# A change to a kernel

A Trainium2 kernel in Tile. Each change is traced through the code before it is run; then its result is given, and at the end why.

## The inputs

From the reference program:

~~~python
D_MODEL = 1024
BATCH = 1
SEQ = 2048
DEPTH = 1
MIX_WIDTH = D_MODEL
HG_HEADS = 4
HG_DK = 128
HG_DV = 128
HG_KEY_WIDTH = HG_HEADS * HG_DK
HG_VAL_WIDTH = HG_HEADS * HG_DV
HG_CHUNK = 64
ATT_HEADS = 8
ATT_KV_HEADS = 2
ATT_GROUP = ATT_HEADS // ATT_KV_HEADS
ATT_HD = 64
ATT_Q_WIDTH = ATT_HEADS * ATT_HD
ATT_KV_WIDTH = ATT_KV_HEADS * ATT_HD
WINDOW = 128
ATT_BLOCK = 128
HG_COLS = 2 * HG_KEY_WIDTH + 2 * HG_VAL_WIDTH
ATT_COLS = ATT_Q_WIDTH + 2 * ATT_KV_WIDTH
IN_COLS = HG_COLS + ATT_COLS
D_FF = 2816
CONV_W = 3
EPS = 1e-6
kernel_name = "hymba_hgrn2_swa_sink_convffn"
_drawn_inputs = setup_inputs
def setup_inputs(seed: int = 0) -> dict:
    key = jax.random.key(seed)
    ks = jax.random.split(key, 16)
    f32 = jnp.float32
    nrm = lambda k, shape, s: jax.random.normal(k, shape, f32) * s
    return {
        "x": jax.random.normal(ks[0], (BATCH, SEQ, D_MODEL), f32),
        "norm_mix_w": 1.0 + nrm(ks[1], (DEPTH, D_MODEL), 0.02),
        "w_in": nrm(ks[2], (DEPTH, D_MODEL, IN_COLS), D_MODEL ** -0.5),
        "b_attn": nrm(ks[3], (DEPTH, ATT_COLS), 0.02),
        "lb_logits": nrm(ks[4], (DEPTH + 1, HG_KEY_WIDTH), 0.1),
        "hg_norm_w": 1.0 + nrm(ks[5], (DEPTH, HG_DV), 0.02),
        "sinks": nrm(ks[6], (DEPTH, ATT_HEADS), 0.5),
        "w_out": nrm(ks[7], (DEPTH, MIX_WIDTH, D_MODEL), MIX_WIDTH ** -0.5),
        "norm_ffn_w": 1.0 + nrm(ks[8], (DEPTH, D_MODEL), 0.02),
        "w_gate": nrm(ks[9], (DEPTH, D_MODEL, D_FF), D_MODEL ** -0.5),
        "w_up": nrm(ks[10], (DEPTH, D_MODEL, D_FF), D_MODEL ** -0.5),
        "conv_w": nrm(ks[11], (DEPTH, CONV_W, D_FF), CONV_W ** -0.5),
        "conv_b": nrm(ks[12], (DEPTH, D_FF), 0.02),
        "w_down": nrm(ks[13], (DEPTH, D_FF, D_MODEL), D_FF ** -0.5),
        "final_norm_w": 1.0 + nrm(ks[14], (D_MODEL,), 0.02),
    }
def setup_inputs(seed=0):
    import zlib
    import numpy as np
    out = dict(_drawn_inputs(seed))
    spreads = {}
    factors = {'norm_mix_w': 2.805,
     'b_attn': 12.252,
     'hg_norm_w': 5.616,
     'sinks': 64.0,
     'norm_ffn_w': 4.266,
     'conv_b': 5.941,
     'final_norm_w': 23.56}
    for name, (base, spread) in spreads.items():
        noise = np.random.default_rng([zlib.crc32(name.encode()), seed]).standard_normal(out[name].shape)
        drawn = base * np.exp(spread * noise) if base else spread * noise
        out[name] = __import__('jax').numpy.asarray(drawn.astype(out[name].dtype))
    for name, factor in factors.items():
        out[name] = (out[name] * factor).astype(out[name].dtype)
    return out
~~~

## The kernel

This version passes the check below. Parts that the changes do not touch are left out, as marked.

~~~python
import math
from contextlib import ExitStack, contextmanager
import concourse.bass as bass
import concourse.tile as tile
from concourse import mybir
from concourse._compat import with_exitstack
F32 = mybir.dt.float32
F32R = mybir.dt.float32r
U32 = mybir.dt.uint32
I32 = mybir.dt.int32
AF = mybir.ActivationFunctionType
ALU = mybir.AluOpType
AX = mybir.AxisListType
PSUM = bass.MemoryType.PSUM
P = 128
D = 1024
KT = D // P
S = 2048
HALF = 1024
NH = S // HALF
TT = HALF // P
NB = HALF // 512
HG = 4
ATT_J = 4
HD = 64
FF = 2816
FT = FF // P
EPS = 1e-6
PIECES = [2, 2, 2, 2, 2, 1]
OPS = ["B11", "T1", "B21", "T2", "T3", "B22", "T4"]
QUADS = ["A11", "A12", "A21", "A22"]
PRODUCTS = [("P1", "A11", "B11"), ("P5", "S1", "T1"), ("P6", "S2", "T2"), ("P3", "S4", "B22"),
            ("P7", "S3", "T3"), ("P2", "A12", "B21"), ("P4", "A22", "T4")]
BEHIND = {1: {0: 1}, 2: {0: "pu", 2: "po", 5: "pot"}}
LEVELS = [1, 2, 4, 8, 16, 32, 64]
NEG = -1.0e30
UT = 7
RAW = 3
GB = 3
WARM = 12
TAIL_WARM = 7
LV = 4
ORDER = """
H0 A0 W0 H0 V0 G0 A0 H0 H0 A0 H0 H1 A0 H1 A1 G1 A1 H1 H1 A1 A1 H2 H1 H2 A2 G2 A2 H2 H2 A2 A2 H2 H3 A3 H3 H3 S A3 H3 A3 H3 A3
"""
SPLIT = (0, 4, 1, 5, 2, 6)
@with_exitstack
def hymba_layer(ctx: ExitStack, tc: tile.TileContext, a: dict, out: bass.AP):
    nc = tc.nc
    def pool(name, bufs=1, space=None, stack=ctx, **kw):
        if space is not None:
            kw["space"] = space
        return stack.enter_context(tc.tile_pool(name=name, bufs=bufs, **kw))
    cp = pool("const")
    xp = pool("x")
    wp = pool("w")
    hp = pool("h")
    sp = pool("small", bufs=2)
    sp.tile([P, 16], F32, name="pad", bufs=1)
# ... lines 60 to 62 left out
    atp = pool("atp", bufs=2, space=PSUM)
    spaces = {"mm": mmp, "hg": hgp, "at": atp}
    def ps(kind, name):
        return spaces[kind].tile([P, 512], F32, tag=kind, name=name)
    aux = ("hg", "at")
    def halves():
        return [(b, slice(b * 512, (b + 1) * 512)) for b in range(NB)]
    nmw = cp.tile([P, KT], F32, name="nmw")
    warm, eps = [t[:, i:i + 1] for t in [cp.tile([P, 2], F32, name="warm")] for i in range(2)]
    battn = cp.tile([P, 6], F32, name="battn")
    bq = cp.tile([P, ATT_J], F32, name="bq")
    hgw = cp.tile([P, 1], F32, name="hgw")
    lbm = cp.tile([P, HG], F32, name="lbm")
    nc.scalar.dma_start(nmw, a["norm_mix_w"])
    ones = cp.tile([P, P], F32, name="ones")
    nc.vector.memset(ones, 1.0)
    nc.gpsimd.memset(eps, EPS)
    ones_r = cp.tile([P, P], F32R, name="ones_r")
    nc.vector.memset(ones_r.bitcast(F32), 1.0)
    ident = cp.tile([P, P], F32, name="ident")
    nc.gpsimd.memset(ident, 1.0)
    nc.gpsimd.affine_select(out=ident, in_=ident, compare_op=ALU.is_equal, fill=0.0,
                            base=0, pattern=[[-1, P]], channel_multiplier=1)
    def without_use(bank, n, behind=None):
        with tc.issue_after(behind.ins) if behind else ExitStack():
            for _ in range(n):
                nc.tensor.matmul(bank[:, 0:P], ones, ones, start=True, stop=True)
    without_use(ps("at", "idle"), WARM)
    state = cp.tile([P, HG, P], F32, name="state")
    nc.vector.memset(state, 0.0)
    kc = cp.tile([P, 2, P], F32R, name="kcarry")
    vc = cp.tile([P, P], F32, name="vcarry")
    halo = cp.tile([P, FT, 2], F32, name="halo")
    nc.vector.memset(halo, 0.0)
    class C:
        pass
    marks = {}
    def constants():
        C.own = cp.tile([P, P], F32, name="own")
        C.ownT = cp.tile([P, P], F32, name="ownT")
        C.prevT = cp.tile([P, P], F32, name="prevT")
        for t, op, sgn in ((C.own, ALU.is_ge, 1), (C.ownT, ALU.is_ge, -1), (C.prevT, ALU.is_gt, 1)):
            nc.gpsimd.memset(t, 1.0)
            nc.gpsimd.affine_select(out=t, in_=t, compare_op=op, fill=0.0, base=0,
                                    pattern=[[-sgn, P]], channel_multiplier=sgn)
        C.lmask = {}
        for m in LEVELS[:5]:
            t = cp.tile([P, 64], F32, name=f"lmask{m}")
            nb = 64 // m
            nc.gpsimd.memset(t, 1.0)
            nc.gpsimd.affine_select(out=t, in_=t, compare_op=ALU.is_ge, fill=0.0, base=0,
                                    pattern=[[-2 * m, nb], [0, m]], channel_multiplier=1)
            nc.gpsimd.affine_select(out=t, in_=t, compare_op=ALU.is_ge, fill=0.0, base=m - 1,
                                    pattern=[[2 * m, nb], [0, m]], channel_multiplier=-1)
            C.lmask[m] = t
        C.battn, C.bq, C.hgw = battn, bq, hgw
        nc.sync.dma_start(battn, a["b_attn"])
        nc.vector.tensor_scalar(C.bq, battn[:, 0:ATT_J], 0.125, None, op0=ALU.mult)
        nc.sync.dma_start(C.hgw, a["hg_norm_w"])
        C.sinkb = cp.tile([P, ATT_J, 2], F32, name="sinkb")
        nc.sync.dma_start(C.sinkb.rearrange("p j k -> p (j k)"), a["sinks"].to_broadcast([P, 8]))
        C.nfw = cp.tile([P, KT], F32, name="nfw")
        nc.sync.dma_start(C.nfw, a["norm_ffn_w"])
        C.fnw = cp.tile([P, KT], F32, name="fnw")
        nc.sync.dma_start(C.fnw, a["final_norm_w"])
        C.cw = cp.tile([P, FT, 4], F32, name="cw")
        nc.sync.dma_start(C.cw, a["conv"])
        lbl = cp.tile([P, 2, HG], F32, name="lbl")
        nc.sync.dma_start(lbl, a["lb_logits"])
        nc.vector.tensor_tensor(lbm, lbl[:, 0], lbl[:, 1], op=ALU.max)
        lbe = cp.tile([P, 2, HG], F32, name="lbe")
        nc.vector.tensor_tensor(lbe, lbl, lbm.unsqueeze(1).to_broadcast([P, 2, HG]), op=ALU.subtract)
        nc.scalar.activation(lbe, lbe, AF.Exp)
        nc.vector.tensor_tensor(lbm, lbe[:, 0], lbe[:, 1], op=ALU.add)
        nc.vector.reciprocal(lbm, lbm)
        C.lb = cp.tile([P, HG], F32, name="lb")
        nc.vector.tensor_tensor(C.lb, lbe[:, 0], lbm, op=ALU.mult)
        C.omlb = cp.tile([P, HG], F32, name="omlb")
        nc.vector.tensor_scalar(C.omlb, C.lb, -1.0, 1.0, op0=ALU.mult, op1=ALU.add)
    def rsqrt(ss, n, scale, keep=None, table=False):
        ms = sp.tile([P, n], F32, tag=f"ms{n}", name="ms")
        nc.vector.tensor_scalar(ms, ss, -0.5 * scale, -0.5 * EPS, op0=ALU.mult, op1=ALU.add)
        y = sp.tile([P, n], F32, tag=f"y{n}{keep}", name="y")
# ... lines 146 to 151 left out
        t = sp.tile([P, n], F32, tag=f"t{n}", name="t")
# ... lines 153 to 157 left out
    def raw4(src):
        t = wp.tile([P, D], F32, tag="raw", name="raw", bufs=RAW)
        if src is not None:
            nc.sync.dma_start(t, src)
        return t
    def prep(src, slots=False):
        raw = raw4(src)
        hi, lo = [hp.tile([P, D], F32R, tag="m", name=f"w{t}", bufs=KT) if slots else
                  wp.tile([P, D], F32R, tag=t, name=f"w{t}", bufs=2) for t in ("hi", "lo")]
        nc.scalar.copy(hi, raw)
        nc.vector.tensor_tensor(lo, raw, hi.bitcast(F32), op=ALU.subtract)
        return hi, lo
    def unit(src, X, name, order=range(KT), kind="mm", then={}, behind={}, in_turn=False):
        hi, lo = src if isinstance(src, tuple) else prep(src)
        o = [ps(aux[b] if kind == "aux" else kind, f"{name}{b}") for b in range(NB)]
        order, mark = list(order), None
        for both in [[h] for h in halves()] if in_turn else [halves()]:
            for i, kt in enumerate(order):
                if i in then:
                    then[i]()
                wh, wl = hi[:, kt * P:(kt + 1) * P], lo[:, kt * P:(kt + 1) * P]
                xh, xl = X[kt]
                if i in behind:
                    mark = marks[behind[i]].ins
                with tc.issue_after(mark) if mark else ExitStack():
                    for w, x, f, l in ((wh, xh, kt == order[0], False), (wh, xl, False, False),
                                       (wl, xh, False, kt == order[-1])):
                        for b, bs in both:
                            marks["unit"] = nc.tensor.matmul(o[b], w, x[:, bs], start=f, stop=l)
        return o
    def new_x():
        return (xp.tile([P, HALF], F32R, tag="xh", name="XH", bufs=KT),
                xp.tile([P, HALF], F32R, tag="xl", name="XL", bufs=KT))
    def split(src, w=None, eng=None, dst=None):
        h, l = dst or new_x()
        if w is None:
            nc.scalar.copy(h, src)
            (eng or nc.vector).tensor_tensor(l, src, h.bitcast(F32), op=ALU.subtract)
        else:
            nc.scalar.activation(h, src, AF.Identity, scale=w)
            nc.vector.scalar_tensor_tensor(l, src, w, h.bitcast(F32), op0=ALU.mult, op1=ALU.subtract)
        return h, l
    class Stats:
        def __init__(self, acc, sq=None, k=0):
            self.acc, self.sq, self.k, self.last = acc, sq, k, None
        def halves(self):
            n = self.acc.shape[-1] // 2
            return [Stats(self.acc[:, i * n:(i + 1) * n], self.sq, self.k) for i in range(2)]
        def square(self, src):
            t = self.acc if self.k == 0 else self.sq()[:, 0:src.shape[-1]] if self.sq else src
            r = nc.scalar.activation(t, src, AF.Square)
            self.k += 1
            if self.k > 1:
                self.last = nc.vector.tensor_tensor(self.acc, self.acc, t, op=ALU.add)
            return r
        def add(self, src, apart=False):
            if apart:
                t = self.sq()[:, 0:src.shape[-1]]
                nc.scalar.activation(t, src, AF.Square)
                return t
            self.square(src)
            return self.last
        def inverse(self, keep, last=None):
            n = self.acc.shape[-1]
            nt = n // P
            st = ps("hg", "pst")
            for src in (self.acc, last):
                if src is not None:
                    for c in range(nt):
                        marks["pst"] = nc.tensor.matmul(st[:, c:c + 1], src[:, c * P:(c + 1) * P], ones[:, 0:1],
                                                        start=src is self.acc and (c == 0 or last is None),
                                                        stop=last is None or src is last,
                                                        skip_group_check=last is not None)
            if last is not None:
                without_use(ps("at", "idle"), TAIL_WARM, marks["pst"])
            rs = self.rs = rsqrt(st[:, 0:nt], nt, 1.0 / D, keep, last is not None)
            dg = self.acc
            return nc.vector.tensor_tensor(dg.rearrange("p (c t) -> p c t", t=P),
                                    ident.unsqueeze(1).to_broadcast([P, nt, P]),
                                    rs.unsqueeze(2).to_broadcast([P, nt, P]), op=ALU.mult)
        def column(self):
            n = self.acc.shape[-1]
            rs = self.rs = sp.tile([P, n // P], F32, tag="rs", name="rs")
            row = dp.tile([1, n], F32, name="row")
            nc.sync.dma_start(row, self.acc[0:1])
            nc.sync.dma_start(rs, row.rearrange("o (c t) -> (o t) c", t=P))
        def everywhere(self, part, kinds):
            n = self.acc.shape[-1]
            for b in range(n // 512):
                a = self.acc[:, b * 512:(b + 1) * 512]
                s = ps(kinds[b % 2], "psum")
                marks["psum"] = nc.tensor.matmul(s, ones, a, start=True, stop=True)
                y, t = part("y"), part("t")
                nc.scalar.activation(y, s, AF.Abs_reciprocal_sqrt, scale=1.0 / D, bias=eps)
                nc.vector.tensor_scalar(a, s, -0.5 / D, -0.5 * EPS, op0=ALU.mult, op1=ALU.add)
                nc.scalar.activation(t, y, AF.Square)
                nc.vector.tensor_tensor(t, t, a, op=ALU.mult)
                nc.vector.scalar_tensor_tensor(a, t, 1.5, y, op0=ALU.add, op1=ALU.mult)
        def spread(self, bank=None):
            n = self.acc.shape[-1]
            w = min(n, 512)
            for b in range(n // w):
                pb = ps(aux[b % 2 if bank is None else bank], "pinv")[:, 0:w]
                marks["pinv"] = nc.tensor.matmul(pb, ones, self.acc[:, b * w:(b + 1) * w], start=True, stop=True)
                if bank is not None:
                    return pb
                nc.scalar.copy(self.acc[:, b * w:(b + 1) * w], pb)
    def inv_tile():
        return xp.tile([P, HALF], F32, tag="inv", name="invb", bufs=1)
    def slot(name):
        return hp.tile([P, HALF], F32, tag="m", name=name, bufs=KT)
    def load(hf, X, stage):
        st = Stats(inv_tile())
        for kt in range(KT):
            x = stage()
            X.append(new_x())
            nc.sync.dma_start(x, a["xT"][kt, :, hf * HALF:(hf + 1) * HALF])
            split(x, nmw[:, kt:kt + 1], dst=X[kt])
            st.add(x)
            yield st
    def cut(h, l, src, c):
        r = nc.scalar.copy(h[:, c], src[:, c])
        nc.vector.tensor_tensor(l[:, c], src[:, c], h[:, c].bitcast(F32), op=ALU.subtract)
        return r
    def head(X):
        st = Stats(inv_tile())
        raw = [raw4(None) for _ in range(3)]
        W = [tuple(wp.tile([P, D], F32R, tag=t, name=f"w{t}", bufs=2) for t in ("hi", "lo")) for _ in range(2)]
# ... lines 286 to 301 left out
        def turn(f, *args):
            with tc.issue_after(on_act[-1].ins) if on_act else ExitStack():
                on_act.append(f(*args))
        def tile_of_x(kt):
            X.append(new_x())
            for c in [h for _, h in halves()] if kt == 0 else [slice(0, HALF)]:
                turn(split_w, xt[kt][:, c], nmw[:, kt:kt + 1], [t[:, c] for t in X[kt]])
        def split_w(src, w, dst):
            h, l = dst
            r = nc.scalar.activation(h, src, AF.Identity, scale=w)
            nc.vector.scalar_tensor_tensor(l, src, w, h.bitcast(F32), op0=ALU.mult, op1=ALU.subtract)
            return r
        def step(u, kt):
            hi, lo = [t[:, kt * P:(kt + 1) * P] for t in W[u]]
            xh, xl = X[kt]
            with tc.issue_after(on_pe[-1].ins) if on_pe else ExitStack():
                for w, x, f, l in ((hi, xh, kt == 0, False), (hi, xl, False, False), (lo, xh, False, kt == KT - 1)):
                    for b, bs in halves():
                        r = nc.tensor.matmul(o[u][b], w, x[:, bs], start=f, stop=l)
                on_pe.append(r)
# ... lines 322 to 339 left out
        F = tuple(hp.tile([P, D], F32R, tag="m", name=f"w{t}", bufs=KT) for t in ("hi", "lo"))
# ... lines 341 to 346 left out
        with tc.issue_after(on_pe[-1].ins):
            st.everywhere(lambda name: slot(name)[:, 0:512], aux)
            st.column()
        with tc.issue_after(marks["psum"].ins):
            f0 = unit(F, X, "f", kind="aux")
        return o, st.acc, st.rs, f0, summed
    def first_unit(X, i, then={}, kind="mm"):
        return unit(a["w_att"][ATT_J + i], X, "kv", kind=kind, then=then)
    def rows(kv):
        return slice(kv * HD, (kv + 1) * HD)
    def att_keys(hf, kv, invb, p):
        KS = p.tile([P, 2, P + HALF], F32R, name="KS")
        V = p.tile([P, 1 + TT, P], F32, name="V")
# ... lines 360 to 362 left out
        kT, vT = [p.tile([P, HALF], F32, tag="t4", name=n, bufs=2) for n in ("kT", "vT")]
        for jj, dst in ((ATT_J, kT), (ATT_J + 1, vT)):
            o = kv[jj - ATT_J]
            for b, bs in halves():
                nc.vector.tensor_tensor(dst[:, bs], o[b], invb[:, bs], op=ALU.mult)
                nc.scalar.activation(dst[:, bs], dst[:, bs], AF.Identity, bias=C.battn[:, jj:jj + 1])
        for kv in range(2):
            r, other = rows(kv), rows(1 - kv)
            nc.scalar.copy(KS[r, kv, P:], kT[r])
            nc.vector.tensor_tensor(KS[other, kv, P:], kT[r], KS[r, kv, P:].bitcast(F32), op=ALU.subtract)
        for b in range(NB):
            pv = ps("at", "pv")
            for i in range(4):
                t0 = (b * 4 + i) * P
                nc.tensor.transpose(pv[:, i * P:(i + 1) * P], vT[:, t0:t0 + P], ident)
            nc.scalar.copy(V[:, 1 + 4 * b:5 + 4 * b].rearrange("p a b -> p (a b)"), pv)
        if hf + 1 < NH:
            nc.vector.tensor_copy(kc, KS[:, :, HALF:HALF + P])
            nc.vector.tensor_copy(vc, V[:, TT])
        return KS, V
    def attend(hf, j, X, invb, KS, V, mix, p):
        o = unit(a["w_att"][j], X, "q")
        qT = slot(f"att{j}")
        for b, bs in halves():
            nc.vector.scalar_tensor_tensor(qT[:, bs], o[b], 0.125, invb[:, bs], op0=ALU.mult, op1=ALU.mult)
            nc.scalar.activation(qT[:, bs], qT[:, bs], AF.Identity, bias=C.bq[:, j:j + 1])
        yield
        scs = []
        for g in range(NB):
            sc = p.tile([P, 2, 4, P], F32, tag="sc", name="sc", bufs=2)
            gs = slice(g * 512, (g + 1) * 512)
            for kv in range(2):
                r, other = rows(kv), rows(1 - kv)
                qh, ql = [p.tile([P, 512], F32R, tag="pp", name=n, bufs=4) for n in ("qh", "ql")]
                nc.scalar.copy(qh[r], qT[r, gs])
                nc.scalar.copy(qh[other], qT[r, gs])
                nc.vector.tensor_tensor(ql[r], qT[r, gs], qh[r].bitcast(F32), op=ALU.subtract)
                nc.scalar.copy(ql[other], ql[r].bitcast(F32))
                for i0 in (0, 2):
                    pb = ps("at", "psc")
                    first = hf == 0 and g == 0 and i0 == 0
                    for i in range(2):
                        n = g * 4 + i0 + i
                        w0 = 1 if first and i == 0 else 0
                        o = pb[:, i * 256 + w0 * P:(i + 1) * 256]
                        ks = slice((n + w0) * P, (n + 2) * P)
                        for t, qx in enumerate((qh, ql)):
                            nc.tensor.matmul(o, qx[:, (i0 + i) * P:(i0 + i + 1) * P], KS[:, kv, ks],
                                             start=t == 0, stop=t == 1)
                    pv = pb.rearrange("p (i w k) -> p i w k", i=2, w=2)
                    dst = sc[:, kv, i0:i0 + 2]
                    if first:
                        nc.vector.memset(dst[:, 0], NEG)
                        nc.scalar.copy(dst[:, 1], pv[:, 1, 0])
                    else:
                        nc.scalar.copy(dst, pv[:, :, 0])
                    nc.vector.copy_predicated(
                        dst, C.own.bitcast(U32).unsqueeze(1).to_broadcast([P, 2, P]), pv[:, :, 1])
            m = p.tile([P, 2, 4], F32, tag="mx", name="m", bufs=2)
            nc.vector.tensor_reduce(m.rearrange("p a b -> p (a b)"),
                                    sc.rearrange("p a b c -> p (a b) c"), axis=AX.X, op=ALU.max)
            sk = C.sinkb[:, j].unsqueeze(2).to_broadcast([P, 2, 4])
            nc.vector.tensor_tensor(m, m, sk, op=ALU.max)
            es = p.tile([P, 2, 4], F32, tag="es", name="es", bufs=2)
            nc.vector.tensor_tensor(es, sk, m, op=ALU.subtract)
            nc.vector.tensor_scalar(m, m, -1.0, None, op0=ALU.mult)
            den = p.tile([P, 2, 4], F32, tag="den", name="den", bufs=2)
# ... lines 430 to 435 left out
            nc.vector.reciprocal(den, den)
            nc.vector.tensor_tensor(sc, sc, den.unsqueeze(3).to_broadcast([P, 2, 4, P]), op=ALU.mult)
            scs.append(sc)
        yield
        for g, sc in enumerate(scs):
            pm = []
            for kv in range(2):
                pm.append([p.tile([P, 4, P], F32, tag="pp", name=n, bufs=4) for n in ("po", "pp")])
                pt = ps("at", "ppt")
                for i in range(4):
                    nc.tensor.transpose(pt[:, i * P:(i + 1) * P], sc[:, kv, i], ident)
                ptv = pt.rearrange("p (i q) -> p i q", i=4)
                for dst, mk in zip(pm[kv], (C.ownT, C.prevT)):
                    nc.vector.tensor_tensor(dst, ptv, mk.unsqueeze(1).to_broadcast([P, 4, P]), op=ALU.mult)
            oT = ps("at", "poT")
            first = None
            for i in (3, 2, 1, 0):
                n = g * 4 + i
                noprev = hf == 0 and n == 0
                for prev in (0,) if noprev else (1, 0):
                    for kv in (1, 0):
                        r = rows(kv)
                        with tc.issue_after(first) if first else ExitStack():
                            mm = nc.tensor.matmul(oT[r, i * P:(i + 1) * P], V[:, n + 1 - prev, r], pm[kv][prev][:, i],
                                                  start=noprev or prev == 1, stop=prev == 0)
                        first = first or mm.ins
            gs = slice(g * 512, (g + 1) * 512)
            if j < ATT_J - 1:
                nc.scalar.copy(qT[:, gs], oT)
                mix[4 + j] = qT
            else:
                if g == 0:
                    mix[4 + j] = new_x()
                h, l = mix[4 + j]
                nc.scalar.copy(h[:, gs], oT)
                nc.vector.tensor_tensor(l[:, gs], oT, h[:, gs].bitcast(F32), op=ALU.subtract)
            yield
    def hgrn(hf, h, X, invb, vs, WG, mix, p, fu=None):
        fu = fu or unit(a["w_f"][h], X, "f")
        f = p.tile([P, HALF], F32, tag="f", name="f", bufs=1)
        for b, bs in halves():
            nc.vector.tensor_tensor(f[:, bs], fu[b], invb[:, bs], op=ALU.mult)
            nc.scalar.activation(f[:, bs], f[:, bs], AF.Sigmoid)
        qu = unit(a["w_q"][h], X, "hq")
        q = slot(f"hg{h}")
        for b, bs in halves():
            nc.vector.scalar_tensor_tensor(q[:, bs], qu[b], 128.0 ** -0.5, invb[:, bs], op0=ALU.mult, op1=ALU.mult)
        nc.vector.tensor_scalar(f, f, C.omlb[:, h:h + 1], C.lb[:, h:h + 1], op0=ALU.mult, op1=ALU.add)
        yield
        QK = p.tile([P, 2, HALF], F32, tag="QK", name="QK", bufs=1)
        Q, K = QK[:, 0], QK[:, 1]
        nc.vector.tensor_scalar(K, f, -1.0, 1.0, op0=ALU.mult, op1=ALU.add)
        nc.vector.tensor_tensor(Q, q, f, op=ALU.mult)
        ST = p.tile([P, TT, P], F32, tag="t4", name="ST", bufs=2)
        def summed_products(x, y):
            d = p.tile([P, 2, 512], F32, tag="G", name="dd", bufs=GB)[:, 0]
            both = p.tile([P, 2, 512], F32R, tag="G", name="dh", bufs=GB)
            hi, lo = both[:, 0], both[:, 1]
            nc.vector.tensor_tensor(d, x, y, op=ALU.mult)
            nc.scalar.copy(hi, d)
            nc.vector.tensor_tensor(lo, d, hi.bitcast(F32), op=ALU.subtract)
            o = ps("hg", "pdiag")
            nc.tensor.matmul(o, ones_r, hi, start=True, stop=False)
            marks[1] = nc.tensor.matmul(o, ones_r, lo, start=False, stop=True)
            return o
        for b, bs in halves():
            pd = summed_products(q[:, bs], K[:, bs])
            nc.vector.tensor_tensor(ST[:, 4 * b:4 * b + 4], pd.rearrange("p (i t) -> p i t", i=4),
                                    ident.unsqueeze(1).to_broadcast([P, 4, P]), op=ALU.mult)
        def gate():
            gu = unit(WG.get(h, a["w_g"][h]), X, "g")
            for b, bs in halves():
                nc.vector.tensor_tensor(q[:, bs], gu[b], invb[:, bs], op=ALU.mult)
                nc.scalar.activation(gu[b], q[:, bs], AF.Sigmoid)
                nc.vector.tensor_tensor(q[:, bs], q[:, bs], gu[b], op=ALU.mult)
        if h == HG - 1:
            gate()
            yield
        F, left = f, None
        R = TT // 2
        def place(m, pl):
            plv = pl.rearrange("p (r b c m) -> p r b c m", r=R, c=2, m=m)
            moved, odd = [p.tile([P, R, 64], F32, tag="lv", name=n, bufs=LV) for n in ("moved", "odd")]
            nc.scalar.copy(moved.rearrange("p r (b m) -> p r b m", m=m), plv[:, :, :, 1])
            nc.scalar.dma_start(odd[0:P - m], moved[m:P])
            STv = ST.rearrange("p (c r) (b w m) -> p c r b w m", c=2, w=2, m=m)
            mk = C.lmask[m].bitcast(U32).rearrange("p (b m) -> p b m", m=m)
            mk = mk.unsqueeze(1).to_broadcast([P, R, 64 // m, m])
            nc.vector.copy_predicated(STv[:, 0, :, :, 1], mk, plv[:, :, :, 0])
            r = slice(0, P - m)
            ov = odd[r].rearrange("p r (b m) -> p r b m", m=m)
            return lambda: nc.vector.copy_predicated(STv[r, 1, :, :, 1], mk[r], ov)
        for m in LEVELS:
            nb = HALF // (2 * m)
            nbc = 64 // m
            Fv = F.rearrange("p (b w) -> p b w", w=2)
            part, step = QK.ap[0], QK.ap[-1][0]
            own = bass.AP(QK.tensor, QK.offset + m * step, [part, [(HALF - m) * step, 2], [2 * m * step, nb], [step, m]])
            far = bass.AP(QK.tensor, QK.offset + m * step, [part, [(HALF - m) * step, 2], [2 * m * step, nb // 2],
                                                           [R * P * step, 2], [step, m]])
            if m > 1:
                G = p.tile([P, 2, HALF // 2], F32, tag="G", name="G", bufs=GB)
                nc.scalar.copy(G.rearrange("p t (b c m) -> p t b c m", c=2, m=m), far)
                pl = ps("hg", "plev")
                if m == 32:
                    for c in range(TT):
                        for b in range(2):
                            x = slice(c % R * P + b * 64 + c // R * m, c % R * P + b * 64 + c // R * m + m)
                            nc.tensor.matmul(pl[2 * b * m:2 * b * m + m, c * m:(c + 1) * m], G[:, 1, x], G[:, 0, x],
                                             start=True, stop=True)
                else:
                    for r in range(R):
                        x = slice(r * P, (r + 1) * P)
                        marks[m] = nc.tensor.matmul(pl[:, x], G[:, 1, x], G[:, 0, x], start=True, stop=True)
            else:
                pl = summed_products(Q.rearrange("p (b w) -> p b w", w=2)[:, :, 1], K.rearrange("p (b w) -> p b w", w=2)[:, :, 0])
            done = nc.vector.tensor_tensor(own, own, Fv.rearrange("p b w -> p w b").unsqueeze(3).to_broadcast([P, 2, nb, m]),
                                           op=ALU.mult)
            if left:
                with tc.issue_after(done.ins):
                    left()
                left = None
            if m < 64:
                nc.vector.tensor_tensor(Fv[:, :, 0], Fv[:, :, 0], Fv[:, :, 1], op=ALU.mult)
                F = Fv[:, :, 0]
            else:
                F = sp.tile([P, nb], F32, tag="F", name="F")
                nc.vector.tensor_tensor(F, Fv[:, :, 0], Fv[:, :, 1], op=ALU.mult)
            if m == 1:
                nc.vector.copy_predicated(ST.rearrange("p c (b w) -> p c b w", w=2)[:, :, :, 1],
                                          C.lmask[1].bitcast(U32).unsqueeze(1).to_broadcast([P, TT, 64]),
                                          pl.rearrange("p (c b) -> p c b", c=TT))
            elif m < 32:
                left = place(m, pl)
            elif m == 32:
                for s0 in range(0, P, 2 * m):
                    nc.scalar.copy(ST[s0:s0 + m, :, s0 + m:s0 + 2 * m],
                                   pl[s0:s0 + m, 0:TT * m].rearrange("p (c m) -> p c m", c=TT))
            else:
                for c in range(2):
                    nc.scalar.copy(ST[0:m, c * R:(c + 1) * R, m:],
                                   pl[c * m:(c + 1) * m].rearrange("p (r c m) -> p r c m", c=2, m=m)[:, :, c])
        yield
        v = vs[h]
        Kn = p.tile([P, TT, P], F32, tag="t4", name="Kn", bufs=2)
        for b in range(NB):
            pk = ps("hg", "pkn")
            for i in range(4):
                c = slice((b * 4 + i) * P, (b * 4 + i + 1) * P)
                nc.tensor.transpose(pk[:, i * P:(i + 1) * P], K[:, c], ident)
            nc.scalar.copy(Kn[:, 4 * b:4 * b + 4].rearrange("p a b -> p (a b)"), pk)
        if h == 0:
            p.tile([P, 16], F32, name="pad", bufs=1)
        SS = p.tile([P, TT, P], F32, tag="SS", name="SS", bufs=1)
        for b in range(NB):
            pu = ps("hg", "pu")
            for i in range(4):
                c = 4 * b + i
                marks["pu"] = nc.tensor.matmul(pu[:, i * P:(i + 1) * P], Kn[:, c], v[:, c], start=True, stop=True)
            for i in range(4):
                c = 4 * b + i
# ... lines 597 to 604 left out
        on = p.tile([P, TT, P], F32, tag="t4", name="on", bufs=2)
        ss = p.tile([P, TT], F32, tag="ss", name="ss", bufs=2)
        po = [ps("hg", "po") for _ in range(NB)]
        for c in range(TT):
            cs = slice(c * P, (c + 1) * P)
            prev = state[:, h] if c == 0 else SS[:, c - 1]
            o = po[c // 4][:, c % 4 * P:(c % 4 + 1) * P]
            nc.tensor.matmul(o, ST[:, c], v[:, c], start=True, stop=False)
            marks["po"] = nc.tensor.matmul(o, Q[:, cs], prev, start=False, stop=True)
        for c in range(TT):
            nc.scalar.activation(on[:, c], po[c // 4][:, c % 4 * P:(c % 4 + 1) * P], AF.Square,
                                 accum_out=ss[:, c:c + 1])
        rs = rsqrt(ss, TT, 1.0 / P)
        if h == HG - 1:
            mix[h] = new_x()
        else:
            mix[h] = g
        for b, bs in halves():
            nc.vector.tensor_tensor(on[:, 4 * b:4 * b + 4], po[b].rearrange("p (i t) -> p i t", i=4),
                                    rs[:, 4 * b:4 * b + 4].unsqueeze(2).to_broadcast([P, 4, P]), op=ALU.mult)
        for b, bs in halves():
            pt = ps("hg", "pot")
            for i in range(4):
                marks["pot"] = nc.tensor.transpose(pt[:, i * P:(i + 1) * P], on[:, 4 * b + i], ident)
            nc.vector.scalar_tensor_tensor(g[:, bs], pt, C.hgw, g[:, bs], op0=ALU.mult, op1=ALU.mult)
            if h == HG - 1:
                hi, lo = mix[h]
                nc.scalar.copy(hi[:, bs], g[:, bs])
                nc.vector.tensor_tensor(lo[:, bs], g[:, bs], hi[:, bs].bitcast(F32), op=ALU.subtract)
        nc.vector.tensor_copy(state[:, h], SS[:, TT - 1])
        yield
    def project_v(hf, parts, X, rs, p):
        v = p.tile([P, HG, TT, P], F32, name="v")
        for tt in range(TT):
            o = ps("mm", "pvv")
            t = slice(tt * P, (tt + 1) * P)
            for kt in range(KT):
                hi, lo = parts[kt // 2]
                xh, xl = X[kt]
                c = slice((kt % 2) * 512, (kt % 2 + 1) * 512)
                nc.tensor.matmul(o, xh[:, t], hi[:, c], start=kt == 0, stop=False)
                nc.tensor.matmul(o, xl[:, t], hi[:, c], start=False, stop=False)
                nc.tensor.matmul(o, xh[:, t], lo[:, c], start=False, stop=kt == KT - 1)
            nc.scalar.activation(v[:, :, tt], o.rearrange("p (h d) -> p h d", h=HG), AF.Identity,
                                 scale=rs[:, tt:tt + 1])
        return [v[:, h] for h in range(HG)]
    def split_into(h, l, src, eng=None):
        return (nc.scalar.copy(h, src),
                (eng or nc.vector).tensor_tensor(l, src, h.bitcast(F32), op=ALU.subtract))
    @contextmanager
    def behind(*instructions):
        with ExitStack() as st:
            for i in instructions:
                st.enter_context(tc.issue_after(i.ins))
            yield
    class Operands:
        def __init__(self, p):
            self.p, self.t = p, {}
        def get(self, op, i):
            if (op, i // 2) not in self.t:
                if op in ("B11", "T1", "B21"):
                    pl, tags, n = self.p, ("xh2", "xl2"), 6
                else:
                    pl, tags, n = xp, ("xh", "xl"), KT
                self.t[op, i // 2] = [pl.tile([P, 2, 512], F32R, tag=t, name=op, bufs=n) for t in tags]
            h, l = self.t[op, i // 2]
            return h[:, i % 2], l[:, i % 2]
    def out_proj(hf, M, p):
        order = [0, 4, 1, 5, 2, 6, 7, 3]
        lo, hi = slice(0, 512), slice(512, HALF)
        acc = inv_tile()
        st = Stats(acc)
        sts = [Stats(acc[:, bs], lambda: p.tile([P, 512], F32, tag="ut", name="sq", bufs=UT)) for _, bs in halves()]
# ... lines 678 to 680 left out
        W = [prep(a["w_out"][d], d > 1) for d in range(4)]
# ... lines 682 to 684 left out
        for d, part in parts:
# ... lines 686 to 689 left out
            if d == KT - 2:
                W += [prep(a["w_out"][k]) for k in (d, d + 1)]
                first = prep_pair(a["w_gate"][0], a["w_gate"][1],
                                  lambda n: p.tile([P, D], F32R, tag="ga", name=n, bufs=2),
                                  lambda n: p.tile([P, 512], F32, tag="ut", name=n, bufs=UT))
# ... lines 695 to 697 left out
            if len(part) == 6:
                for b, bs in halves():
                    nc.vector.tensor_tensor(t[:, bs], t[:, bs], o[b], op=ALU.add)
                continue
            k = kept[d] = dp.tile([P, HALF], F32, name=f"keep{hf}{d}")
            u = v[d - 4] if d >= 4 else None
            w = [t[:, bs] if d < KT - 1 else p.tile([P, 512], F32, tag="ut", name="v7", bufs=UT) for _, bs in halves()]
            sums = []
            for b, bs in halves():
                added = nc.vector.tensor_tensor(t[:, bs], t[:, bs], o[b], op=ALU.add)
                if b == 0:
# ... lines 709 to 718 left out
            if d < 4:
                split_into(*ops.get("B11", d), t[:, lo])
                t1 = p.tile([P, 512], F32, tag="ut", name="t1", bufs=UT)
# ... lines 722 to 735 left out
        def leftovers(copied):
            with behind(copied, *last):
                for f in sums:
                    added = f()
            with behind(added):
                first["rest"]()
                nc.vector.tensor_tensor(w[0], w[0], u[:, lo], op=ALU.subtract)
                for i in range(4):
                    marks = split_into(*ops.get("T4", i), w[0] if i == 3 else v[4 + i][:, lo])
            return marks
        return kept, ops, st, first, leftovers
    def prep_pair(src1, src2, home=None, ut=None):
        r1, r2 = raw4(src1), raw4(src2)
        lo, hi = slice(0, 512), slice(512, D)
        def ring():
            return (wp.tile([P, D], F32R, tag="hi", name="whi", bufs=2),
                    wp.tile([P, D], F32R, tag="lo", name="wlo", bufs=2))
        def m(name, shape=[P, D], dt=F32R):
            return hp.tile(shape, dt, tag="m", name=name, bufs=KT)
        A = None if home else ring()
# ... lines 756 to 759 left out
        else:
            S = m("S", [P, D], F32)
            S1, S2, S4 = S[:, lo], S[:, hi], r1[:, hi]
        B = Sh, Sl = [(home or m)(n) for n in ("Sh", "Sl")]
# ... lines 764 to 772 left out
        if not A:
            A = ring()
            split_into(*A, r1)
        R = ring()
        dd = m("S4", [P, 2, 512])
        def rest():
            split_into(*R, r2)
            split_into(dd[:, 0], dd[:, 1], S4)
# ... lines 781 to 785 left out
    def pair_unit(W, ops, p, evac, then={}, behind_first=None):
        before = []
        def prod(o, w, t, more=False):
            with behind(*before) if behind_first else ExitStack():
                before[:] = [product(o, w, t, more)]
        def product(o, w, t, more):
            wh, wl = W[w]
            then.pop(w, lambda: None)()
            for i in range(4):
                xh, xl = ops.get(t, i)
                ws = slice(i * P, (i + 1) * P)
                nc.tensor.matmul(o, wh[:, ws], xh, start=i == 0 and not more, stop=False, skip_group_check=more)
                nc.tensor.matmul(o, wh[:, ws], xl, start=False, stop=False, skip_group_check=more)
                r = nc.tensor.matmul(o, wl[:, ws], xh, start=False, stop=i == 3, skip_group_check=more)
            return r
        def out(o, name):
            t = p.tile([P, 512], F32, tag="ut", name=name, bufs=UT)
            copied[:] = [nc.scalar.copy(t, o)]
            return t
        copied = []
        X = ps("mm", "X")
# ... lines 807 to 810 left out
        Z = ps("at", "Z")
        prod(Z, "A12", "B21")
        evac(0, 0, Z, s1)
        if behind_first:
            Y = ps("hg", "Y")
# ... lines 816 to 824 left out
            X = ps("mm", "X")
# ... lines 826 to 830 left out
        Y = ps("hg", "Y")
# ... lines 832 to 840 left out
    def gate_up(hf, ops, hs, nxt, last, p):
        acts = {op: [dp.tile([P, n, 512], F32, name=f"act{hf}{op}{i}") for i, n in enumerate(PIECES)] for op in OPS}
        lo, hi = slice(0, 512), slice(512, HALF)
        invb = hs.acc
        def ring(name):
            return p.tile([P, 512], F32, tag="ut", name=name, bufs=UT)
        srcs = [w[2 * pr:2 * pr + 2] for pr in range(FT // 2) for w in (a["w_gate"], a["w_up"])]
        for pr in range(FT // 2):
            f0 = 2 * pr
            W, nxt = nxt, None
            ga = [p.tile([P, HALF + 64], F32, tag="ga", name="ga", bufs=2)[:, 0:2 + HALF] for _ in range(2)]
            def gate(i, j, x, y):
                dst = ga[i][:, 2 + j * 512:2 + (j + 1) * 512]
                iv = invb[:, j * 512:(j + 1) * 512]
                if y is not None:
                    nc.vector.tensor_tensor(dst, x, y, op=ALU.add)
                    x = dst
                later.append(lambda: nc.vector.tensor_tensor(dst, x, iv, op=ALU.mult))
                if pr:
                    flush()
            def flush():
                while later:
                    later.pop(0)()
# ... lines 864 to 866 left out
                def behind_first(copied):
                    nonlocal nxt
                    with behind(*last(copied)):
                        nxt = prep_pair(srcs[1][0], srcs[1][1])
# ... lines 871 to 888 left out
            def up(i, j, x, y):
                dst = ys[i][:, j * 512:(j + 1) * 512]
                if y is not None:
                    nc.vector.tensor_tensor(y, x, y, op=ALU.add)
                    x = y
                nc.vector.tensor_tensor(dst, x, dst, op=ALU.mult)
            W = nxt
# ... lines 896 to 913 left out
    def down(hf, kept, acts, p):
        lo, hi = slice(0, 512), slice(512, HALF)
        final = hf + 1 == NH
        NP = len(PIECES)
        def ring(name):
            return p.tile([P, 512], F32, tag="ut", name=name, bufs=UT)
        todo = [(name, w, t, j) for name, w, t in PRODUCTS for j in range(NP)]
        S = {}
        def w_raw(q, j, home=(p, "xl2", 6)):
            pl, tag, n = home
            t = pl.tile([P, PIECES[j], 512], F32, tag=tag, name="wr", bufs=n)
            nc.sync.dma_start(t, a["w_down"][QUADS.index(q), :, 2 * j:2 * j + PIECES[j]])
            return t
        def w_op(w, j):
            if w == "S1":
                r1, r2 = w_raw("A21", j), w_raw("A22", j)
                t = S[j] = p.tile([P, PIECES[j], 512], F32, tag="xh2", name="S", bufs=6)
# ... lines 931 to 943 left out
        def prep_piece(k):
            name, w, op, j = todo[k]
            raw = wp.tile([P, PIECES[j], 512], F32, tag="raw", name="raw", bufs=RAW)
# ... lines 947 to 956 left out
            for t, (pl, tags, n) in zip((raw, src), homes):
                h, l = [pl.tile([P, PIECES[j], 512], F32R, tag=g, name=g + "d", bufs=n) for g in tags]
# ... lines 959 to 962 left out
        def load_h():
            for d in range(KT):
                t = slot(f"h{d}")
                nc.sync.dma_start(t, kept[d])
                hh.append(t)
        def weigh(d, bs):
            t = hh[d][:, bs]
            return nc.scalar.activation(t, t, AF.Identity, scale=C.fnw[:, d:d + 1])
        def add(t, o):
            nc.vector.tensor_tensor(t, t, o, op=ALU.add)
        def done(st, d, bs):
            st.add(hh[d][:, bs])
            weigh(d, bs)
        def product(k, o, d, cols=slice(0, 512)):
            name, _, _, j = todo[k]
            (ah, al), (wh, wl) = ready[k]
            more = name not in ("P1", "P2", "P5")
            n = PIECES[j]
            c = slice(d * P, (d + 1) * P)
            for i in range(n):
                f, l = j == 0 and i == 0 and not more, j + 1 == NP and i + 1 == n
                nc.tensor.matmul(o, wh[:, i, c], ah[:, i, cols], start=f, stop=False, skip_group_check=more)
                nc.tensor.matmul(o, wh[:, i, c], al[:, i, cols], start=False, stop=False, skip_group_check=more)
                nc.tensor.matmul(o, wl[:, i, c], ah[:, i, cols], start=False, stop=l, skip_group_check=more)
        ready = {k: prep_piece(k) for k in range(2)}
        load_h()
        X, xs, acc = [], None, None
        end = len(todo) - NP
        for k, (name, _, _, j) in enumerate(todo):
            if k + 2 < len(todo):
                ready[k + 2] = prep_piece(k + 2)
            if j == 0:
# ... lines 995 to 1000 left out
                if name == "P3":
                    acc = inv_tile() if final else wp.tile([P, HALF], F32, tag="raw", name="sums", bufs=RAW)
                    s1, s2 = [Stats(acc[:, bs], lambda: p.tile([P, 512], F32, tag="ut", name="fsq", bufs=UT))
                              for bs in (lo, hi)]
                if name == "P2" and not final:
                    stage = iter(("xh2", "xl2") * (KT // 2))
                    loading = load(hf + 1, X, lambda: p.tile([P, HALF], F32, tag=next(stage), name="x", bufs=6))
# ... lines 1008 to 1070 left out
    def finish(hf, hh, st, bs, queues, inv=None):
        for d in range(KT):
            t = hh[d][:, bs]
            nc.vector.tensor_tensor(t, t, st.acc if inv is None else inv, op=ALU.mult)
            queues[d % len(queues)].dma_start(out[d, :, hf * HALF + bs.start:hf * HALF + bs.stop], t)
    X = []
    *nxt, summed = X, *head(X)
    for hf in range(NH):
        X, kv, invb, rs, f0 = nxt
        with ExitStack() as st:
            p = pool(f"mix{hf}", stack=st, reuse_waits="tile")
            KS, V = att_keys(hf, kv, invb, p)
            mix = [None] * KT
            vs = []
            M, WG = {}, {}
# ... lines 1086 to 1113 left out
    def cols(w, idx):
        t = w[:, idx].reshape(KT, P, len(idx))
        return t.transpose(1, 0, 2).reshape(P, -1)
# ... lines 1117 to 1150 left out
def kernel(**inputs):
# ... lines 1152 to 1156 left out
    aps = {k[3:]: nc.dram_tensor(k, v.shape, mybir.dt.from_np(v.dtype), kind="ExternalInput").ap()
           for k, v in arrays.items()}
    out = nc.dram_tensor("out", (KT, P, S), F32, kind="ExternalOutput").ap()
# ... lines 1160 to 1164 left out
~~~

## The check

Each version is built for the chip and then run in the instruction-level simulator with its race detector on. The run must end, and the outputs must be finite and agree with the reference within bounds. A version can fail by a data race, a semaphore race, a deadlock, NaN or inf, wrong values, a read of memory that it has not written, or a refusal by the build. The simulator fills memory that was never written with NaN and refuses most reads of bytes that still belong to an earlier tile. Tile gives a tile its slot at its first write; tiles of one tag take their slots in the order in which the code first writes them, while other ready work may be reordered; a deadlock over slots is found when the kernel is built.

## Change 1, to the kernel above

~~~diff
--- before.py
+++ after.py
@@ -544,9 +544,11 @@
                             nc.tensor.matmul(pl[2 * b * m:2 * b * m + m, c * m:(c + 1) * m], G[:, 1, x], G[:, 0, x],
                                              start=True, stop=True)
                 else:
+                    n = 32 if m < 32 else P
                     for r in range(R):
-                        x = slice(r * P, (r + 1) * P)
-                        marks[m] = nc.tensor.matmul(pl[:, x], G[:, 1, x], G[:, 0, x], start=True, stop=True)
+                        for i in range(0, P, n):
+                            x = slice(r * P + i, r * P + i + n)
+                            marks[m] = nc.tensor.matmul(pl[i:i + n, x], G[:, 1, x], G[:, 0, x], start=True, stop=True)
             else:
                 pl = summed_products(Q.rearrange("p (b w) -> p b w", w=2)[:, :, 1], K.rearrange("p (b w) -> p b w", w=2)[:, :, 0])
             done = nc.vector.tensor_tensor(own, own, Fv.rearrange("p b w -> p w b").unsqueeze(3).to_broadcast([P, 2, nb, m]),
~~~

### Trace

1. There is one hunk, in `hgrn`'s `for m in LEVELS`, in the branch for m > 1 and m != 32. It sets `n = 32 if m < 32 else P`. Each 128x128 product per r becomes 128/n products into `pl[i:i + n, x]`, with x shifted by i. It touches the "hg" PSUM tile `plev`, reads of G, and `marks[m]`. No tile, tag or semaphore is added.

2. Which bytes are written at m = 2? n = 32, R = 4, i in 0, 32, 64, 96.
   - r = 0, i = 0: x = 0:32, output partitions 0:32, columns 0:32.
   - r = 0, i = 32: partitions 32:64, columns 32:64.
   - r = 2, i = 64: x = 320:352, partitions 64:96.
   - r = 3, i = 96: x = 480:512, partitions 96:128.

   Each partition therefore gets 4 x 32 = 128 of its 512 columns. Partition 0 gets 0:32, 128:160, 256:284 plus four more up to 288, and 384:416. The old form wrote all 512. m = 4, 8 and 16 follow the same pattern. For m = 64, n = P gives i = 0 alone and x = r*P:(r+1)*P, which is the old instruction, with `pl[0:128, x]`.

3. Are the operands legal? `G[:, 1, x]` is 128 partitions by 32 columns (stationary) and `G[:, 0, x]` is 128 by 32 (moving), so the output is 32 by 32. The output starts at partition 0, 32, 64 or 96, and the Trainium skill's TensorE page allows column tiles at exactly those starts. The contraction uses all 128 rows, so the tiles share one row position and no two different row tiles write the bank. Operands are fp32 and the output is fp32. This raises no refusal.

4. Does `start=True` on each small product damage a neighbour? The PSUM page says the clear removes bits, not data, over the bank in the quadrants written. Product (r=1, i=0) clears quadrant 0's bits after (r=0, i=0) finished as a single start/stop group. Nothing accumulates later onto those elements, so their data stays. The suspicion closes on `start=True, stop=True`.

5. Are the needed numbers inside the diagonal blocks? A level-m pair lies inside an aligned group of 2m packed positions, and 2m is 4, 8, 16 or 32 for m = 2 to 16. Groups aligned to 2m never cross a multiple of 32. `lmask{m}` keeps partition p minus 2m*b in 0..m-1, so for column group b the kept partitions are 2mb to 2mb+m-1. The columns of b in `pl` are 2mb to 2mb+2m-1, in the same 32-block. For m = 16, b = 3: partitions 96:112, columns 96:128, which is block i = 96. For c = 1, `odd` is shifted by m: `odd[0:P - m]` takes `moved[m:P]`, so source partitions 112:128 are used, also block 96. Arithmetically the mask selects only written values.

6. Who reads `pl`, and how widely? `left = place(m, pl)` runs for 1 < m < 32. Its first instruction is `nc.scalar.copy(moved.rearrange("p r (b m) -> p r b m", m=m), plv[:, :, :, 1])`. This has no mask and covers all 128 partitions, all r and all b. At m = 2, partition 0, r = 0, b = 8, c = 1 is column 8*4 + 2 = 34. Step 2 leaves partition 0 with columns 0:32 in r = 0, so columns 34 and 35 are not written by this tile. The same copy at partition 127 reads columns 2 and 3, also unwritten. Three quarters of the read falls outside the blocks.

7. Does some other write fill those bytes under this tile? `pl = ps("hg", "plev")` is a fresh tile, and the only writers between it and `place` are the shown matmuls. There is no memset. The bank served earlier "hg" tiles, such as `pdiag` from `summed_products`, which fills 512 columns, or the level-1 `pl`. So the bytes outside the blocks belong to an earlier tile, or are NaN if the bank is new. The simulator refuses a read of the former. The pool's buffer count is in a left-out line, and either case is a read of bytes this tile did not write.

8. Would the masks rescue it? `copy_predicated(STv[:, 0, :, :, 1], mk, plv[:, :, :, 0])` drops unmasked values only after its source is read, and it too spans all partitions. The ScalarE copy has no predicate at all. The mask protects ST's values, not the read.

9. Remaining places: at m = 32 the untouched branch writes partitions 0:32 and 64:96 over columns 0:256, and its copies read exactly `pl[s0:s0 + m, 0:TT * m]`. `marks[m]` has no shown reader for m = 2 to 16 and now names the last block's matmul, which completes last by TensorE's program order.

10. Weighing: legality, bits and masked arithmetic all close. The one fault is the full-width read of `plev` at m = 2, head 0 of the first half, certain on every schedule and met first. The forecast is a refused read of bytes not written by the current tile.

Verdict before the run: it reads memory that it has not written, or goes out of bounds (chance of passing: 4 in 100).

### Result

The version read memory that it had not written, or went out of bounds.

~~~text
RuntimeError: Attempt to read data for psum tensor plev_652 (id: 19) accessed memory that's potentially conflicting with
  - pdiag_635 (line 66, id: 17)
~~~

## Trying a fix

Steps 6 and 7 found this fault: `plev_652` (id 19) is the tile read, and `pdiag_635` (line 66, id 17) is the earlier tile whose bytes lie between the blocks. Both reads in `place` and the `moved` DMA need full width, so one zero fill before the products serves all.

~~~diff
--- before.py
+++ after.py
@@ -546,4 +546,6 @@
                 else:
                     n = 32 if m < 32 else P
+                    if m < 32:
+                        nc.vector.memset(pl, 0.0)
                     for r in range(R):
                         for i in range(0, P, n):
~~~

The fill gives every byte of `plev` an owner at levels 2 to 16, and each product overwrites its block with `start=True`. Zeros outside the blocks are masked away. The new risk is order: the tile's first write moves to VectorE, which must wait for the older `hg` slot. Code order of `hg` tiles stays the same, and their readers come earlier, so a slot deadlock is unlikely. The build already accepted the small products. Chance of passing: 88 in 100.

The patched version passed the check.

The pass confirms that filling `plev` before the products cures the refused read; the patched version was not run on a chip. All the small products stay. At levels 2 to 16 the products now wait for a VectorE fill that the change did not have. The fill leaves what reaches `ST` as it was, so it only quiets the check: the masks already discarded every byte outside the blocks, and the products overwrite the rest. Not quite right is "need full width": the reads in `place` span it as written, but the masks select only values inside the 32-blocks.

## Why change 1 failed

The rule that decides comes from the check: most reads of bytes that still belong to an earlier tile are refused, whatever a later mask discards. Before the change each product wrote `pl[:, x]`, 128 × 128 per r, so all 512 columns were the tile's own.

On a chip (not run) the code suggests no harm. `C.lmask[m]` selects only values inside the 32-blocks, also after the shift by m through `odd`, so stale values never enter `ST`. Only the checker objects.

The trace in hindsight. Steps 2 and 6 decided it and hold. Step 7 left open whether the bytes were another tile's or NaN; the result settles it as another tile's, a `pdiag`, which step 7 had named. The pool's buffer count stood in a left-out line and was not needed. That step 6's unmasked copy is the refused read is likely but not shown, since the message names only tiles. Step 8's remark that `copy_predicated` reads its source before masking is not shown by a run either. The patched version fills the whole tile, so its pass does not tell the two reads apart.

To carry over. When matmuls are narrowed to diagonal blocks of a PSUM tile, compare the written partition and column ranges with every later read of that tile: a mask applied afterwards protects the result, but an unmasked copy before it still reads the unwritten bytes.
